# A change to a kernel

A Trainium2 kernel in Tile. Each change is traced through the code before it is run; then its result is given, and at the end why.

## The inputs

From the reference program:

~~~python
D_MODEL = 1024
BATCH = 1
SEQ = 512
DEPTH = 1
HEAD_DIM = 64
N_Q_HEADS = 8
N_KV_HEADS = 2
Q_GROUP = N_Q_HEADS // N_KV_HEADS
ATTN_WIDTH = N_Q_HEADS * HEAD_DIM
KV_WIDTH = N_KV_HEADS * HEAD_DIM
WINDOW = 128
ATTN_BLOCK = 128
ROPE_DIM = HEAD_DIM // 4
ROPE_THETA = 500000.0
N_G_HEADS = 8
G_HEAD_DIM = 64
GMLP_WIDTH = N_G_HEADS * G_HEAD_DIM
CHUNK = 128
MIX_WIDTH = ATTN_WIDTH + GMLP_WIDTH
IN_WIDTH = ATTN_WIDTH + 2 * KV_WIDTH + 2 * GMLP_WIDTH
SPLITS = (ATTN_WIDTH, ATTN_WIDTH + KV_WIDTH, ATTN_WIDTH + 2 * KV_WIDTH,
          ATTN_WIDTH + 2 * KV_WIDTH + GMLP_WIDTH)
N_EXPERTS = 32
TOP_K = 4
D_EXPERT = D_MODEL
SWIGLU_LIMIT = 7.0
SWIGLU_ALPHA = 1.702
EXPERT_BLOCK = 256
LN_EPS = 1e-5
DEEPNORM_ALPHA = (2.0 * DEPTH) ** 0.25
DEEPNORM_BETA = (8.0 * DEPTH) ** -0.25
kernel_name = "hybrid_swa_sink_gmlp_moe_deepnorm"
_first_inputs = setup_inputs
_narrow_inputs = setup_inputs
~~~

The reference program's inputs, by name, type and shape:

~~~text
x: float32 [1, 512, 1024]
positions: int32 [1, 512]
ln_in_g: float32 [1024]
ln_in_b: float32 [1024]
w_in: float32 [1, 1024, 1792]
b_in: float32 [1, 1792]
sinks: float32 [1, 8]
gn_g: float32 [1, 64]
gn_b: float32 [1, 64]
w_s: float32 [1, 8, 128, 128]
b_s: float32 [1, 8, 128]
w_out: float32 [1, 1024, 1024]
b_out: float32 [1, 1024]
ln1_g: float32 [1, 1024]
ln1_b: float32 [1, 1024]
w_router: float32 [1, 1024, 32]
b_router: float32 [1, 32]
w_gate_up: float32 [1, 32, 1024, 2048]
b_gate_up: float32 [1, 32, 2048]
w_down: float32 [1, 32, 1024, 1024]
b_down: float32 [1, 32, 1024]
ln2_g: float32 [1, 1024]
ln2_b: float32 [1, 1024]
~~~

## The kernel

This version passes the check below. Parts that the changes do not touch are left out, as marked.

~~~python
import math
from contextlib import ExitStack
import numpy as np
import concourse.bass as bass
import concourse.tile as tile
from concourse import mybir
from concourse._compat import with_exitstack
from concourse.masks import make_identity
F32 = mybir.dt.float32
F32R = mybir.dt.float32r
BF = mybir.dt.bfloat16
I32 = mybir.dt.int32
# ... lines 13 to 15 left out
OP = mybir.AluOpType
AX = mybir.AxisListType
PSUM = bass.MemoryType.PSUM
P = 128
D = 1024
S = 512
T = S // P
KT = D // P
# ... lines 24 to 26 left out
E = 32
TOPK = 4
EPS = 1e-5
ALPHA = 2.0 ** 0.25
MAGIC = 12582912.0
NEG = -1e30
# ... lines 33 to 38 stand in the diff
    m, e = math.frexp(v)
    return math.ldexp(round(math.ldexp(m, n)), e - n)
PI2 = 2.0 * math.pi
C1 = 6.28125
C2 = _bits(PI2 - C1, 11)
C3 = PI2 - C1 - C2
# ... lines 45 to 51 left out
PLAN = "L SS SS X SS SS X SS " + "L " * 17 + "SS"
@with_exitstack
def kernel_body(ctx: ExitStack, tc: tile.TileContext, x, pos, gb_in, w_in, b_in, sinks,
                      gn_g, gn_b, w_sT, b_sT, w_out, b_out, ln1_g, ln1_b, w_router, b_router,
                      w_gu, b_gu, w_dn, b_dn, ln2_g, ln2_b, out, plan=PLAN):
# ... lines 57 to 60 left out
    ring = ctx.enter_context(tc.tile_pool(name="ring", bufs=NRING_A, reuse_waits="tile"))
    split = ctx.enter_context(tc.tile_pool(name="split", bufs=NSPLIT))
    dram = ctx.enter_context(tc.tile_pool(name="dram", bufs=1, space=bass.MemoryType.DRAM))
    h1d = dram.tile([S, D], F32, name="h1d")
    keep = ctx.enter_context(tc.tile_pool(name="keep", bufs=1))
# ... lines 66 to 72 left out
    def ps_acc():
        return ps[0].tile([P, 2, 512], F32, name="acc", bufs=3)
# ... lines 75 to 80 left out
            return ring.tile(shape, F32, name="raw")
        i = turn[0]
        turn[0] = (i + 1) % (NRING_A + NRING_B)
        return rings[0 if i < NRING_A else 1][0].tile(shape, F32, name="raw")
    def load_w(src):
        raw = ring_tile([P, 4, 512])
        nc.sync.dma_start(out=raw, in_=src)
        return raw
    lo_turn = [0, 1 << 30, 3]
    def split_half(src):
        hi = split.tile([P, 2, 512], F32R, name="hi")
        lo = split.tile([P, 2, 512], F32R, name="lo")
# ... lines 93 to 99 stand in the diff
        def __init__(self):
            self.raw, self.parts, self.taken, self.done = [], {}, 0, 0
        def add(self, raw):
            self.raw.append(raw)
        def take(self, look=LOOK):
            q = self.taken
            self.taken += 1
            while self.done <= q + look and self.done < 2 * len(self.raw):
# ... lines 108 to 110 left out
            return self.parts.pop(q)
    stream = Stream()
    def neg_rsqrt(pool, dst, src, shape, scale, tag):
        w = pool.tile([P, 3] + shape, F32, name=tag, bufs=2)
        a, y, z = w[:, 0], w[:, 1], w[:, 2]
        vec = nc.vector
        vec.tensor_scalar(a, src, scale, EPS, op0=OP.mult, op1=OP.add)
        vec.tensor_scalar(y.bitcast(I32), a.bitcast(I32), 1, None, op0=OP.logical_shift_right)
        vec.tensor_scalar(y.bitcast(I32), y.bitcast(I32), -1, 1597463007, op0=OP.mult, op1=OP.add)
        vec.tensor_scalar(a, a, 0.5, None, op0=OP.mult)
        for it in range(3):
            if shape == [1]:
                vec.tensor_scalar(z, y, y, a, op0=OP.mult, op1=OP.mult)
            else:
                vec.tensor_mul(z, y, y)
                vec.tensor_mul(z, z, a)
            vec.scalar_tensor_tensor(dst if it == 2 else y, z, 1.5, y, op0=OP.subtract, op1=OP.mult)
    def finish(pool, mv, n):
        rb = pool.tile([P, 2, n], F32, name="rb%d" % n, bufs=2)
        neg_rsqrt(pool, rb[:, 0], mv[:, :, 1], [n], 1.0, "nr%d" % n)
        nc.vector.tensor_mul(rb[:, 1], mv[:, :, 0], rb[:, 0])
# ... lines 132 to 135 left out
    hn = keep.tile([P, T, D], F32, name="hn")
    with ExitStack() as pc:
        def rpool(stack, name, bufs):
            return stack.enter_context(tc.tile_pool(name=name, bufs=bufs, side="right", reuse_waits="tile"))
        pw = rpool(pc, "pw", 1)
        wk = rpool(pc, "wk", 2)
# ... lines 142 to 146 left out
        for t in range(T):
            nc.sync.dma_start(out=hn[:, t], in_=xs[:, t])
# ... lines 149 to 151 left out
        nc.gpsimd.affine_select(out=mlow, in_=ones, pattern=[[1, P]], compare_op=OP.is_ge, fill=0.0,
                                base=0, channel_multiplier=-1)
        mup = pin.tile([P, P], F32, name="mup")
        nc.gpsimd.affine_select(out=mup, in_=ones, pattern=[[-1, P]], compare_op=OP.is_gt, fill=0.0,
                                base=0, channel_multiplier=1)
        msel = pin.tile([P, P], U8, name="msel")
        tril = pin.tile([P, P], F32, name="tril")
        nc.gpsimd.affine_select(out=tril, in_=ones, pattern=[[-1, P]], compare_op=OP.is_ge, fill=0.0,
                                base=0, channel_multiplier=1)
# ... lines 161 to 170 left out
        raw_kv = ring.tile([P, 4, 512], F32, name="raw")
# ... lines 172 to 177 left out
        gbb = ring_tile([P, 4, 512]).rearrange("p a b -> p (a b)").rearrange("p (a d) -> p a d", d=D)
        for j in range(2):
            nc.sync.dma_start(out=gbb[:, j], in_=bass.AP(tensor=gb_in.tensor, offset=gb_in.offset + j * D,
                                                         ap=[[0, P], [1, D]]))
        for c in (0, 512):
            raws += [load_w(wov[:, 0:4, c:c + 512]), load_w(wov[:, 4:8, c:c + 512])]
        for raw in raws:
            stream.add(raw)
# ... lines 186 to 199 left out
        gb = pst.tile([P, 2, KT], F32, name="gb")
        nc.vector.tensor_copy(gb.rearrange("p a k -> p (a k)"), gbp[:, 0:16])
        def stats(ts):
            n = len(ts)
            mv = wk.tile([P, n, 2], F32, name="mv%d" % n)
            for i, src in enumerate(ts):
                st = wk.tile([P, 2, 6], F32, name="st")
                for j in range(2):
                    nc.vector.bn_stats(st[:, j], src[:, j * 512:(j + 1) * 512])
                nc.vector.bn_aggr(mv[:, i], st)
            return finish(wk, mv, n)
        for t in (0, 2):
            r, b = stats([hn[:, t], hn[:, t + 1]])
            for j in range(2):
                nc.vector.tensor_scalar(hn[:, t + j], hn[:, t + j], r[:, j:j + 1], b[:, j:j + 1],
                                        op0=OP.mult, op1=OP.add)
        tT = pw.tile([P, 2, KT, S], F32R, name="tT")
        def split_T(src_p, k):
            nc.scalar.copy(out=tT[:, 0, k], in_=src_p)
            nc.vector.tensor_sub(tT[:, 1, k], src_p, tT[:, 0, k])
        for k in range(KT):
            pt = ps_m()
            for t in range(T):
                nc.tensor.transpose(pt[:, t * P:(t + 1) * P], hn[:, t, k * P:(k + 1) * P], ident)
            hf = pst.tile([P, S], F32, name="hf", bufs=2)
            nc.scalar.activation(hf, pt, AF.Identity, scale=gb[:, 0, k:k + 1], bias=gb[:, 1, k:k + 1])
# ... lines 226 to 229 left out
        nc.vector.tensor_tensor(ang, posf[:, :, None].to_broadcast([P, T, 8]),
                                inv[:, None, :].to_broadcast([P, T, 8]), op=OP.mult)
# ... lines 232 to 236 left out
        def rnd(dst, src, scale):
            v.tensor_scalar(dst, src, scale, MAGIC, op0=OP.mult, op1=OP.add)
            v.tensor_scalar(dst, dst, -MAGIC, None, op0=OP.add)
        rnd(mq[:, 0], angf, 1.0 / 4096.0)
        v.scalar_tensor_tensor(trm[:, 0], mq[:, 0], -4096.0, angf, op0=OP.mult, op1=OP.add)
# ... lines 242 to 270 left out
        def proj(n):
            acc = [ps_one() for _ in range(T)]
            kk = 1024 // n
            for q in range(KT // kk):
                hi, lo = stream.take()
# ... lines 276 to 297 left out
        acc = proj(512)
# ... lines 299 to 301 left out
        acc = proj(256)
# ... lines 303 to 309 left out
        acc = None
        def attend(n):
# ... lines 312 to 325 left out
            nc.scalar.activation(qh[:, :, 0], qv, AF.Copy, scale=0.125)
            nc.vector.scalar_tensor_tensor(qh[:, :, 1], qv, 0.125, qh[:, :, 0], op0=OP.mult, op1=OP.subtract)
            qhf = qh.bitcast(F32)
            qT = att.tile([P, NQ, P], F32R, name="qT")
            for g in range(NKV):
# ... lines 331 to 334 left out
                nc.scalar.copy(out=qT[:, g * 4:g * 4 + 4], in_=pt.rearrange("p (h q) -> p h q", h=4))
            for g in range(NKV):
# ... lines 337 to 343 left out
                if n:
                    nc.scalar.copy(out=sb, in_=sp[:, :, 0:P])
                else:
                    nc.vector.memset(sb, NEG)
                nc.vector.copy_predicated(sb, msel[:, None, :].to_broadcast([P, 4, P]), sp[:, :, P:256])
# ... lines 349 to 355 left out
                for j in range(4):
                    nc.scalar.activation(sb[:, j], sb[:, j], AF.Exp, bias=sm[:, 1, j:j + 1], scale=1.0,
                                         accum_out=sm[:, 3, j:j + 1])
# ... lines 359 to 365 left out
                nc.vector.tensor_mul(pcur, ptv, mlow[:, None, :].to_broadcast([P, 4, P]))
                if n:
                    pprv = att.tile([P, 4, P], F32, name="pprv", bufs=2)
                    nc.vector.tensor_mul(pprv, ptv, mup[:, None, :].to_broadcast([P, 4, P]))
# ... lines 370 to 376 left out
                nc.vector.tensor_tensor(qk[:, n, g * 256:(g + 1) * 256].rearrange("p (h d) -> p h d", d=HD),
                                        po[:, 0:256].rearrange("p (h d) -> p h d", d=HD),
                                        sm[:, 4, :, None].to_broadcast([P, 4, HD]), op=OP.mult)
        def gate_in():
            acc = proj(512)
            for t in range(T):
                nc.vector.tensor_add(gv[:, t], acc[t], bin_t[:, 1280:1792])
                nc.scalar.activation(gv[:, t], gv[:, t], AF.Gelu)
            for t in (0, 2):
# ... lines 386 to 390 left out
                nc.vector.tensor_tensor(gt, gt, gm[:, 0, :, :, None].to_broadcast([P, 2, NQ, HD]), op=OP.subtract)
                nc.scalar.activation(sq, gt, AF.Square)
                nc.vector.reduce_sum(gm[:, 1], sq, axis=AX.X)
                neg_rsqrt(pin, gm[:, 0], gm[:, 1], [2, NQ], 1.0 / HD, "nr8")
                nc.vector.scalar_tensor_tensor(gt, gt, -1.0, gm[:, 0, :, :, None].to_broadcast([P, 2, NQ, HD]),
                                               op0=OP.mult, op1=OP.mult)
                for j in range(2):
                    eng = nc.gpsimd if t == 0 else nc.vector
                    eng.tensor_mul(gt[:, j], gt[:, j], gng[:, None, :].to_broadcast([P, NQ, HD]))
                    eng.tensor_add(gt[:, j], gt[:, j], gnb[:, None, :].to_broadcast([P, NQ, HD]))
# ... lines 401 to 407 left out
        bo = pin.tile([P, D], F32, name="bo")
        nc.gpsimd.dma_start(out=bo, in_=rows(b_out, D))
        nc.gpsimd.tensor_scalar(gbb, gbb, ALPHA, None, op0=OP.mult)
        nc.gpsimd.tensor_add(gbb[:, 1], gbb[:, 1], bo)
        for t in range(T):
            nc.gpsimd.tensor_mul(hn[:, t], hn[:, t], gbb[:, 0])
            nc.gpsimd.tensor_add(hn[:, t], hn[:, t], gbb[:, 1])
        acc = proj(512)
        for t in range(T):
            nc.vector.tensor_add(gu[:, t], acc[t], bin_t[:, 768:1280])
        for t in range(T):
            nc.scalar.activation(gu[:, t], gu[:, t], AF.Gelu)
        nc.gpsimd.affine_select(out=wst, in_=wst, pattern=[[0, NQ], [1, P]], compare_op=OP.is_ge,
                                fill=0.0, base=0, channel_multiplier=-1)
        for h in range(NQ):
# ... lines 423 to 427 left out
            nc.vector.scalar_tensor_tensor(gs, pmv, bst[:, h:h + 1], gs, op0=OP.add, op1=OP.mult)
        pa.close()
        for k in range(KT):
            pt = ps_m()
            for t in range(T):
                src = qk[:, t, k * P:(k + 1) * P] if k < 4 else gu[:, t, (k - 4) * P:(k - 3) * P]
                nc.tensor.transpose(pt[:, t * P:(t + 1) * P], src, ident)
            split_T(pt, k)
        pi.close()
        rt = ctx.enter_context(tc.tile_pool(name="rt", bufs=1, reuse_waits="tile"))
        ring_b = late.enter_context(tc.tile_pool(name="ringb", bufs=NRING_B, reuse_waits="tile"))
        rings.append((ring_b, NRING_B))
        wk2 = rpool(pc, "wk2", 2)
        l1 = [wk2.tile([P, D], F32, name="bc") for _ in range(2)]
        nc.sync.dma_start(out=l1[0], in_=rows(ln1_g, D))
        nc.sync.dma_start(out=l1[1], in_=rows(ln1_b, D))
        nc.scalar.activation(l1[0], l1[0], AF.Copy, scale=-1.0)
        wr = wk2.tile([P, KT, E], F32, name="wr", bufs=1)
        nc.sync.dma_start(out=wr, in_=w_router.rearrange("o (k p) e -> p (o k) e", p=P))
        brt = wk2.tile([P, E], F32, name="brt", bufs=1)
        nc.sync.dma_start(out=brt, in_=rows(b_router, E))
        wrh = wk2.tile([P, KT, 2, E], F32R, name="wrh", bufs=1)
        nc.scalar.copy(out=wrh[:, :, 0], in_=wr)
        nc.gpsimd.tensor_sub(wrh[:, :, 1], wr, wrh[:, :, 0])
        E2 = 2 * E
        def iota(tile_ap, n, base=0, cm=0):
            nc.gpsimd.iota(tile_ap, pattern=[[1, n]], base=base, channel_multiplier=cm,
                           allow_small_or_imprecise_dtypes=True)
        prow = rt.tile([P, 1], F32, name="prow")
        iota(prow, 1, cm=1)
        ie = rt.tile([P, E], F32, name="ie")
        iota(ie, E)
        slot1 = rt.tile([P, 2 * P], F32, name="slot1")
        nc.gpsimd.memset(slot1[:, 192:256], -1.0)
        iota(slot1[:, 0:192], 192, base=1)
        itok = rt.tile([P, S], F32, name="itok")
        iota(itok, S)
        oneb = rt.tile([P, P], BF, name="oneb")
        nc.gpsimd.memset(oneb, 1.0)
# ... lines 467 to 481 stand in the diff
        zro = rt.tile([P, E], F32, name="zro")
        nc.gpsimd.memset(zro, 0.0)
        aux = rt.tile([P, T, E, 4], F32R, name="aux")
        aux0 = rt.tile([P, T, 4], F32R, name="aux0")
        for t in range(T):
            nc.vector.tensor_copy(aux[:, t, :, 3], zro)
# ... lines 488 to 498 stand in the diff
        for q in range(2):
            hi, lo = stream.take()
            for k in (2 * q, 2 * q + 1):
                for t in range(T):
# ... lines 503 to 509 stand in the diff
            o = ps_one() if t else ps_pair("accD")[:, 0]
# ... lines 511 to 525 stand in the diff
                h = hn[:, t, c * 512:(c + 1) * 512]
                b = l1[1][:, c * 512:(c + 1) * 512]
                nc.vector.scalar_tensor_tensor(h, h, r, b, op0=OP.mult, op1=OP.add)
            nc.gpsimd.dma_start(out=h1d[t * P:(t + 1) * P, :], in_=hn[:, t])
            for c in range(2):
                pt = ps_m()
                for j in range(4):
                    k = c * 4 + j
                    nc.tensor.transpose(pt[:, j * P:(j + 1) * P], hn[:, t, k * P:(k + 1) * P], ident)
                pv = pt.rearrange("p (k q) -> p k q", k=4)
                ks = slice(c * 4, c * 4 + 4)
                nc.scalar.copy(out=hT[:, 0, ks], in_=pv)
                nc.vector.tensor_sub(hT[:, 1, ks], pv, hT[:, 0, ks])
                for k in range(c * 4, c * 4 + 4):
                    nc.tensor.matmul(pl[:, 0:2 * E], lhsT=hT[:, 0, k], rhs=wrh[:, k].rearrange("p a e -> p (a e)"),
                                     start=k == 0, stop=False)
                    nc.tensor.matmul(pl[:, 0:E], lhsT=hT[:, 1, k], rhs=wrh[:, k, 0], start=False, stop=k == KT - 1)
            lg = wk.tile([P, E], F32, name="lg")
            nc.vector.tensor_add(lg, pl[:, 0:E], brt)
            nc.vector.tensor_add(lg, lg, pl[:, E:2 * E])
            m8 = wk.tile([P, 8], F32, name="m8")
            i8 = wk.tile([P, 8], U32, name="i8")
            tk = wk.tile([P, 4, 4], F32, name="tk")
            nc.vector.max(out=m8, in_=lg)
            nc.vector.tensor_scalar(tk[:, 2, 0:1], m8[:, 0:1], -1.0, None, op0=OP.mult)
            nc.scalar.activation(tk[:, 1], m8[:, 0:4], AF.Exp, bias=tk[:, 2, 0:1], scale=1.0,
                                 accum_out=tk[:, 2, 1:2])
            nc.vector.max_index(i8, m8, lg)
            nc.vector.tensor_copy(tk[:, 0], i8[:, 0:4])
            eq = wk.tile([P, 4, E], F32, name="eq")
            for j in range(4):
                nc.vector.tensor_scalar(eq[:, j], ie, tk[:, 0, j:j + 1], tk[:, 1, j:j + 1],
                                        op0=OP.is_equal, op1=OP.mult)
            nc.vector.reduce_sum(G[:, t], eq.rearrange("p j e -> p e j"), axis=AX.X)
            nc.vector.tensor_scalar(M2[:, t, 0], G[:, t], 0.0, None, op0=OP.is_gt)
            nc.vector.reciprocal(tk[:, 2, 2:3], tk[:, 2, 1:2])
# ... lines 562 to 568 stand in the diff
    mw = late.enter_context(tc.tile_pool(name="mw", bufs=2, reuse_waits="tile"))
    words = plan.split()
    nx, nl, ns = words.count("X"), words.count("L"), 2 * words.count("SS")
    assert words[0] == "L" and nx + nl + ns == E
    nxt = {"X": 1, "L": 1 + nx, "SS": nx + nl}
    steps = []
    for i, w in enumerate(words):
        if i == 0:
            steps.append((0, "L", 0))
        elif w == "SS":
            steps += [(nxt[w], "S", 0), (nxt[w] + 1, "S", 1)]
# ... lines 580 to 584 left out
    for r, w, _ in steps:
        cap[r] = {"X": 192, "L": 128, "S": 64}[w]
    pp = ps_m()
    for t in range(T):
        o = pp[:, t * E:(t + 1) * E]
        nc.tensor.matmul(o, lhsT=before, rhs=M2[:, t, 0], start=True, stop=t == 0)
        for u in range(t):
            nc.tensor.matmul(o, lhsT=oneb, rhs=M2[:, u, 0], start=False, stop=u == t - 1)
    tab = moe.tile([P, 3, T, E], F32R, name="tab")
    tabf = tab.bitcast(F32)
    nc.vector.scalar_tensor_tensor(tab[:, 0], pp[:, 0:T * E].rearrange("p (t e) -> p t e", e=E), 1.0, M2[:, :, 0],
                                   op0=OP.add, op1=OP.mult)
    nc.vector.tensor_copy(tab[:, 1], G)
# ... lines 598 to 625 stand in the diff
        nc.vector.tensor_copy(order, po_[0:1, 0:E])
    def tables():
        trt = mw.tile([E, 3, S], F32R, name="y", bufs=1)
        for j in range(3):
            pg = ps_m()
            for t in range(T):
                nc.tensor.transpose(pg[0:E, t * P:(t + 1) * P], tabf[:, j, t], ident)
            nc.vector.tensor_copy(trt[:, j], pg[0:E])
            yield
        pg = ps_m()
        for j in range(3):
            for t in range(T):
                nc.tensor.matmul(pg[:, (j * T + t) * E:(j * T + t + 1) * E], lhsT=trt[:, j, t * P:(t + 1) * P],
# ... lines 639 to 644 left out
        capr = mw.tile([P, E], F32, name="capr", bufs=1)
# ... lines 646 to 649 left out
        gover = mw.tile([P, T, E], F32, name="sh", bufs=1)
        nc.vector.tensor_tensor(gover, vpos, capr[:, None, :].to_broadcast([P, T, E]), op=OP.is_gt)
        ovs = mw.tile([P, E], F32, name="capr2", bufs=1)
# ... lines 653 to 656 left out
        ovt = mw.tile([1, 1], F32, name="ovt", bufs=1)
        nc.vector.reduce_sum(ovt, pg[0:1, 0:E], axis=AX.X)
        nc.vector.tensor_copy(over[:, E:E + 1], ovt)
        gsum = mw.tile([P, T, E], F32, name="oh", bufs=1)
        nc.gpsimd.tensor_add(gsum, aux.bitcast(F32)[:, :, :, 1], aux.bitcast(F32)[:, :, :, 2])
        nc.gpsimd.tensor_mul(gover, gover, gsum)
        nc.gpsimd.dma_start(out=god, in_=gover)
        yield
    def residual():
        wdn = mw.tile([3 * E, S], F32R, name="sh", bufs=1)
# ... lines 667 to 673 stand in the diff
        for j, a in enumerate((1, 1, 2)):
            nc.gpsimd.tensor_copy(gl[:, :, j], tabf[:, a])
        pg = ps_m()
        for t in range(T):
            nc.tensor.transpose(pg[0:3 * E, t * P:(t + 1) * P], gl[:, t].rearrange("p a e -> p (a e)"), ident)
        nc.vector.tensor_copy(wdn, pg[0:3 * E])
        for t in range(T):
            for c in range(2):
                pg = ps_m()
                nc.tensor.matmul(pg, lhsT=wdn[:, t * P:(t + 1) * P], rhs=bdn[:, c * 512:(c + 1) * 512],
                                 start=True, stop=True)
                h = hn[:, t, c * 512:(c + 1) * 512]
                nc.vector.scalar_tensor_tensor(h, h, ALPHA, pg, op0=OP.mult, op1=OP.add)
# ... lines 687 to 697 left out
    def fetch(i, j):
        e = expert(i)
        raw = ring_tile([P, 4, 512])
        sel = e if i == 0 else bass.ds(e, 1)
        if j < 8:
            c, k = divmod(j, 4)
            src = guv[0, e, k, :, :, c] if i == 0 else guv[0, sel, k, :, :, c].rearrange("o p q g j -> p (o q) g j")
            nc.sync.dma_start(out=raw.rearrange("p (q g) j -> p q g j", g=2), in_=src)
        else:
            src = dnv[0, e, j - 8] if i == 0 else dnv[0, sel, j - 8].rearrange("o p n -> p (o n)")
            nc.sync.dma_start(out=raw.rearrange("p a b -> p (a b)"), in_=src)
        stream.add(raw)
    def fetch_cols(i, c):
        raw = ring_tile([P, 4, 512])
        for j in range(2):
            src = dnv[0, bass.ds(expert(i), 1), 2 + j].rearrange("o p (q d) -> p (o q) d", q=2)
            nc.sync.dma_start(out=raw[:, 2 * j:2 * j + 2], in_=src[:, :, c * 512:(c + 1) * 512])
        stream.add(raw)
    XT, XG, SL, YH = {}, {}, {}, {}
    def prep(u):
        r, off, pair = u
        first = u == (0, 0, False)
        oh = mw.tile([P, T, P], F32R, name="oh", bufs=1)
        wq = 64 if pair and not off else P
        for q in range(P // wq):
            for t in range(T):
                nc.vector.tensor_scalar(oh[:, t, q * wq:(q + 1) * wq], slot1[:, off:off + wq],
                                        tabf[:, 0, t, 0:1] if first else vpos[:, t, r + q:r + q + 1], None,
                                        op0=OP.is_equal)
# ... lines 727 to 729 left out
        for t in range(T):
            nc.tensor.matmul(pa[:, 0:na], lhsT=oh[:, t],
                             rhs=aux0[:, t] if first else aux[:, t, r:r + na // 4].rearrange("p r a -> p (r a)"),
                             start=t == 0, stop=t == T - 1)
        sl = mw.tile([P, 4], F32, name="sl", bufs=5)
        idx = mw.tile([P, 1], I32, name="idx", bufs=2)
        for q in range(P // wq):
            h = slice(q * wq, q * wq + wq)
# ... lines 738 to 741 left out
        xg = mw.tile([P, D], F32, name="xg", bufs=1)
# ... lines 743 to 746 left out
    def prep_t(u):
        pair = u[2]
        xg = XG.pop(u)
        xT = mw.tile([P, KT, 2, P], F32R, name="xT")
        XT[u] = xT
        for c in range(2):
# ... lines 753 to 756 left out
            split_pair(xT, c, pt, pair)
# ... lines 758 to 761 left out
    def split_pair(dst, c, pt, pair):
        ks = slice(c * 4, c * 4 + 4)
        if pair:
            pv = pt.rearrange("p (k m s) -> p k m s", k=4, m=2)
            dv = dst[:, ks].rearrange("p k m (a s) -> p k m a s", a=2)
            nc.scalar.copy(out=dv[:, :, :, 0], in_=pv)
            nc.vector.tensor_sub(dv[:, :, :, 1], pv, dv[:, :, :, 0])
        else:
            pv = pt.rearrange("p (k s) -> p k s", k=4)
            nc.scalar.copy(out=dst[:, ks, 0], in_=pv)
            nc.vector.tensor_sub(dst[:, ks, 1], pv, dst[:, ks, 0])
    def scatter(u):
        sh = mw.tile([P, S], F32R, name="sh", bufs=1)
        nc.vector.tensor_scalar(sh, itok, SL[u][:, 0:1], None, op0=OP.is_equal)
        y = YH[u]
        n = 64 if u[2] and u[1] else P
        for t in range(T):
            for c in range(2):
# ... lines 780 to 782 left out
                h = hn[:, t, c * 512:(c + 1) * 512]
                nc.vector.tensor_add(h, h, pt)
                yield
    side = []
    clock = [0]
    def pump():
        clock[0] += 1
        for ent in side:
            if ent[1] <= clock[0]:
                try:
                    ent[1] = clock[0] + (next(ent[0]) or 0)
                except StopIteration:
                    side.remove(ent)
                    return pump()
                return
    def drain(g):
        for _ in g:
            pass
    def drain_all():
        while side:
            drain(side.pop(0)[0])
    def chain(gs):
        for g in gs:
            yield from g
    def units(i):
        r, w, m = steps[i]
        if w == "X":
            return [(r, 0, False), (r, P, True)]
# ... lines 811 to 824 stand in the diff
    routing()
    drain(prep_t((0, 0, False)))
    side += [[tables(), 0], [residual(), 0]]
    NS = len(steps)
    seq = []
    for i in range(NS):
# ... lines 831 to 837 left out
    def fetch_next():
        if todo:
            i, j = todo.pop(0)
# ... lines 841 to 843 left out
                fetch_cols(i, j - 10)
    for _ in range(12):
        fetch_next()
    state = {}
    def begin(i):
        r, w, m = steps[i]
# ... lines 850 to 856 stand in the diff
    for i in range(NS):
        groups += [u for u in units(i) if u not in groups]
    def load_group(u):
        n = groups.index(u)
        if u not in XG:
# ... lines 862 to 866 left out
    def plan_prep(i, ph):
        if i + 1 >= NS:
            return
        w, (_, w1, m1) = steps[i][1], steps[i + 1]
        if w1 == "S" and m1 == 1:
            return
        nu = units(i + 1)
        if ph == "A" and w != "X":
            side.insert(1 if i == 0 else 0, [load_group(nu[0]), 0])
        if ph == "D0":
            if w == "X":
                side.insert(0, [load_group(nu[0]), 0])
            if w1 == "X":
                side.insert(0, [load_group(nu[1]), 0])
    def swiglu(i, accs, c):
        r, w, m = steps[i]
        st = state[i]
        for u, acc in zip(st["us"], accs):
            pair = u[2]
            n_ = 64 if pair else P
            g = mw.tile([P, 2, 512], F32, name="sg")
            if pair:
                nc.scalar.copy(out=g[0:64], in_=acc[64:128])
                nc.vector.tensor_add(g[0:64], g[0:64], acc[0:64])
                ga, ua = g[0:64, 0], g[0:64, 1]
            else:
                ga, ua = acc[:, 0], acc[:, 1]
            nc.vector.tensor_scalar(g[0:n_, 0], ga, 7.0, None, op0=OP.min)
            nc.scalar.activation(g[0:n_, 0], g[0:n_, 0], AF.Gelu_apprx_sigmoid)
# ... lines 896 to 913 stand in the diff
    def phase_up(i, c):
        st = state[i]
        m = steps[i][2]
# ... lines 917 to 931 stand in the diff
            else:
                pump()
        while waiting["pend"]:
            waiting["pend"].pop(0)()
        swiglu(i, accs, c)
    def phase_down(i, half):
        st = state[i]
        m = steps[i][2]
        while half and st["pend"]:
            st["pend"].pop(0)()
        if half == 0:
            st["dn"] = [ps_acc() for _ in st["us"]]
            if i == NS - 1:
                st["dn"].append(ps_acc())
        for k in range(half * 4, half * 4 + 4):
            if k % 2 == 0:
                fetch_next()
# ... lines 949 to 955 stand in the diff
    def settle():
        while scat:
            ent = scat.pop()
            if ent in side:
                side.remove(ent)
                drain(ent[0])
    def output(i, u, a, y, c, ys):
        m = steps[i][2]
        h = slice(0, P)
        if u[2]:
            h, o = slice(m * 64, m * 64 + 64), slice(64 - m * 64, 128 - m * 64)
            nc.scalar.copy(out=ys[h, c], in_=a[o])
            nc.vector.tensor_add(ys[h, c], ys[h, c], a[h])
            a = ys[:, c]
        gcol = SL[u][h, 1:2]
# ... lines 971 to 977 stand in the diff
            YH[u] = mw.tile([P, 2, 2, 512], F32R, name="y", bufs=1)
        return YH[u]
    def outputs(i):
        for u, a in zip(state[i]["us"], state[i]["dn"]):
            output(i, u, a, y_tile(i, u), slice(0, 2), ys_tile(u))
            if steps[i][1:] != ("S", 0):
                scat.append([scatter(u), 0])
                side.append(scat[-1])
        state.pop(i - 1, None)
    ov = out.rearrange("o (t p) d -> p (o t) d", p=P)
    def norm_params():
        gb2 = ring.tile([P, 4, 512], F32, name="raw").rearrange("p a b -> p (a b)").rearrange("p (a d) -> p a d", d=D)
        nc.sync.dma_start(out=gb2[:, 0], in_=rows(ln2_g, D))
        nc.sync.dma_start(out=gb2[:, 1], in_=rows(ln2_b, D))
        nc.gpsimd.tensor_scalar(gb2[:, 0], gb2[:, 0], -1.0, None, op0=OP.mult)
        return gb2
    def norm_out(sums, gb2):
        q = rt.tile([P, 2, T], F32, name="q2")
        zs = [ring.tile([P, 4, 512], F32, name="raw") for _ in range(2)]
        z = [zs[t // 2].rearrange("p a b -> p (a b)")[:, t % 2 * D:t % 2 * D + D] for t in range(T)]
        for t in range(T):
            m = q[:, 0, t:t + 1]
            nc.vector.tensor_scalar(m, sums[:, t, 0:1], sums[:, t, 1:2], -1.0 / D, op0=OP.add, op1=OP.mult)
            junk = ps_acc().rearrange("p a b -> p (a b)")
            nc.scalar.activation(junk, hn[:, t], AF.Square, bias=m, scale=1.0, accum_out=q[:, 1, t:t + 1])
        for ts in ((0, 1), (2, 3)):
            for t in ts:
                if t:
                    nc.vector.scalar_tensor_tensor(z[t], hn[:, t], q[:, 0, t:t + 1], gb2[:, 0], op0=OP.add, op1=OP.mult)
            r = q[:, 1, ts[0]:ts[0] + 2]
            neg_rsqrt(rt, r, r, [2], 1.0 / D, "nrz")
            if not ts[0]:
                nc.vector.tensor_mul(q[:, 0, 0:1], q[:, 0, 0:1], q[:, 1, 0:1])
                nc.scalar.activation(z[0], hn[:, 0], AF.Identity, scale=q[:, 1, 0:1], bias=q[:, 0, 0:1])
                nc.gpsimd.tensor_mul(z[0], z[0], gb2[:, 0])
                nc.gpsimd.tensor_add(z[0][:, 0:512], z[0][:, 0:512], gb2[:, 1, 0:512])
        for t in (1, 2, 3):
            nc.vector.scalar_tensor_tensor(z[t], z[t], q[:, 1, t:t + 1], gb2[:, 1], op0=OP.mult, op1=OP.add)
            nc.sync.dma_start(out=ov[:, t], in_=z[t])
        nc.vector.tensor_add(z[0][:, 512:D], z[0][:, 512:D], gb2[:, 1, 512:D])
        nc.scalar.dma_start(out=ov[:, 0], in_=z[0])
    def ending():
        i = NS - 1
        st = state[i]
        u, m = st["us"][0], steps[i][2]
        while st["pend"]:
            st["pend"].pop(0)()
        drain_all()
        gb2 = norm_params()
        sh = mw.tile([P, S], F32R, name="sh", bufs=1)
        nc.vector.tensor_scalar(sh, itok, SL[u][:, 0:1], None, op0=OP.is_equal)
        acc, y, ys = st["dn"], y_tile(i, u), ys_tile(u)
        n = 64 if u[2] and u[1] else P
        sums = rt.tile([P, T, 2], F32, name="sum2")
        def place(t, c):
            pt = ps_m()
            for j in range(2):
                nc.tensor.matmul(pt, lhsT=sh[0:n, t * P:(t + 1) * P], rhs=y[0:n, j, c], start=j == 0, stop=j == 1)
            h = hn[:, t, c * 512:(c + 1) * 512]
            nc.vector.scalar_tensor_tensor(h, pt, 1.0, h, op0=OP.mult, op1=OP.add, accum_out=sums[:, t, c:c + 1])
        for c in range(2):
# ... lines 1039 to 1045 stand in the diff
                place(t, 0)
        for t in range(T):
            place(t, 1)
        norm_out(sums, gb2)
    for i, ph in seq:
        if ph == "A":
            begin(i)
        if ph in ("A", "D0"):
# ... lines 1054 to 1057 left out
        if i == NS - 1 and ph == "D0":
            lo_turn[1] = lo_turn[0]
# ... lines 1060 to 1063 left out
        if ph == "D0":
            left = [e for e in side if e not in scat]
            for ent in left:
                side.remove(ent)
                drain(ent[0])
# ... lines 1069 to 1072 left out
    some = nc.values_load(over[0:1, E:E + 1], min_val=0, max_val=S * TOPK)
    with tc.If(some > 0), ExitStack() as po:
        ob = po.enter_context(tc.tile_pool(name="ob", bufs=1))
        ow = po.enter_context(tc.tile_pool(name="ow", bufs=2))
        xa = ob.tile([P, 2, KT, S], F32R, name="xa")
        ha = ob.tile([P, 2, KT, S], F32R, name="ha")
        for t in range(T):
            xt = ow.tile([P, D], F32, name="xt")
            nc.sync.dma_start(out=xt, in_=h1d[t * P:(t + 1) * P, :])
            for k in range(KT):
# ... lines 1083 to 1088 left out
        with tc.For_i(0, E, 1) as rv:
            more = nc.values_load(over[0:1, bass.ds(rv, 1)], min_val=0, max_val=S)
            with tc.If(more > 0):
# ... lines 1092 to 1094 left out
                def dense(src, c, k, raw_src, accs):
                    raw = ow.tile([P, 512], F32, name="raw2")
                    nc.sync.dma_start(out=raw.rearrange("p (g j) -> p g j", j=raw_src.shape[-1]), in_=raw_src)
                    hi = ow.tile([P, 512], F32R, name="hi2")
                    lo = ow.tile([P, 512], F32R, name="lo2")
                    nc.scalar.copy(out=hi, in_=raw)
                    nc.vector.tensor_sub(lo, raw, hi)
                    for t in range(T):
                        o = accs[t // 2][:, t % 2]
                        a, b = (src[:, j, k, t * P:(t + 1) * P] for j in range(2))
                        nc.tensor.matmul(o, lhsT=a, rhs=hi, start=k == 0, stop=False)
                        nc.tensor.matmul(o, lhsT=a, rhs=lo, start=False, stop=False)
                        nc.tensor.matmul(o, lhsT=b, rhs=hi, start=False, stop=k == KT - 1)
                for c in range(4):
                    br = ow.tile([P, 2, 256], F32, name="br")
                    nc.sync.dma_start(out=br, in_=b_gu[0, bass.ds(ev, 1)].rearrange("o (g c j) -> o g c j", g=2, c=4)[
                        :, :, c].to_broadcast([P, 2, 256]))
                    accs = [ps_acc(), ps_acc()]
                    for k in range(KT):
                        dense(xa, c, k, gun[0, bass.ds(ev, 1), k, :, :, c].rearrange("o p g j -> p (o g) j"), accs)
                    for t in range(T):
# ... lines 1116 to 1120 left out
                        nc.vector.scalar_tensor_tensor(g[:, 1], g[:, 1], 1.0, g[:, 0], op0=OP.add, op1=OP.mult)
# ... lines 1122 to 1125 left out
                        ks, ts = slice(2 * c, 2 * c + 2), slice(t * P, (t + 1) * P)
                        nc.scalar.copy(out=ha[:, 0, ks, ts], in_=pv)
                        nc.vector.tensor_sub(ha[:, 1, ks, ts], pv, ha[:, 0, ks, ts])
                for c in range(2):
                    accs = [ps_acc(), ps_acc()]
                    for k in range(KT):
                        dense(ha, c, k, dnn[0, bass.ds(ev, 1), k, :, c].rearrange("o p j -> p o j"), accs)
                    for t in range(T):
                        h = hn[:, t, c * 512:(c + 1) * 512]
                        nc.vector.scalar_tensor_tensor(h, accs[t // 2][:, t % 2], gcol[:, t:t + 1], h,
                                                       op0=OP.mult, op1=OP.add)
        sums = ob.tile([P, T, 2], F32, name="sums")
        nc.vector.reduce_sum(sums, hn.rearrange("p t (c d) -> p t c d", c=2), axis=AX.X)
        norm_out(sums, norm_params())
_OUT = (1, 512, 1024)
def _layout(i):
    i = {k: np.asarray(v) for k, v in i.items()}
    a = {
        "x": i["x"], "pos": i["positions"].reshape(T, P).T,
        "gb_in": np.concatenate([i["ln_in_g"].reshape(KT, P), i["ln_in_b"].reshape(KT, P)]),
# ... lines 1146 to 1148 left out
        "w_router": i["w_router"], "b_router": i["b_router"], "w_gu": i["w_gate_up"], "b_gu": i["b_gate_up"],
# ... lines 1150 to 1165 left out
~~~

## The check

Each version is built for the chip and then run in the instruction-level simulator with its race detector on. The run must end, and the outputs must be finite and agree with the reference within bounds. A version can fail by a data race, a semaphore race, a deadlock, NaN or inf, wrong values, a read of memory that it has not written, or a refusal by the build. The simulator fills memory that was never written with NaN and refuses most reads of bytes that still belong to an earlier tile. Tile gives a tile its slot at its first write; tiles of one tag take their slots in the order in which the code first writes them, while other ready work may be reordered; a deadlock over slots is found when the kernel is built.

## Change 1, to the kernel above

~~~diff
--- before.py
+++ after.py
@@ -33,6 +33,8 @@
 NRING_A = 3
 NRING_B = 4
 NSPLIT = 6
+FM = 23
+NPOOL = 6
 LOOK = 4
 INV_FREQ = [float(v) for v in np.float32(500000.0) ** (-np.arange(0, 16, 2, dtype=np.float32) / np.float32(16))]
 def _bits(v, n):
@@ -93,7 +95,7 @@
         nc.scalar.copy(out=hi, in_=src)
         lo_turn[0] += 1
         late_ = lo_turn[0] - lo_turn[1]
-        eng = nc.gpsimd if (lo_turn[0] % 3 == 0 if late_ < 0 else late_ == lo_turn[2]) else nc.vector
+        eng = nc.gpsimd if 0 <= lo_turn[0] - FM < NPOOL or (lo_turn[0] % 3 == 0 if late_ < 0 else late_ == lo_turn[2]) else nc.vector
         eng.tensor_sub(lo, src, hi)
         return hi, lo
     class Stream:
@@ -467,15 +469,17 @@
         before = rt.tile([P, P], BF, name="before")
         nc.gpsimd.affine_select(out=before, in_=oneb, pattern=[[1, P]], compare_op=OP.is_gt, fill=0.0,
                                 base=0, channel_multiplier=-1)
-        mhalf = rt.tile([E2, 2, P], F32, name="mhalf")
+        mhalf = rt.tile([P, 2, P], F32, name="mhalf")
         nc.gpsimd.memset(mhalf, 1.0)
         nc.gpsimd.memset(mhalf[:, 1, 64:P], 0.0)
-        base = rt.tile([E2, E], F32, name="base")
-        nc.vector.tensor_scalar(base, ie[0:E2], -1.0, float(E - 1), op0=OP.mult, op1=OP.add)
+        base = rt.tile([P, E], F32, name="base")
+        nc.vector.tensor_scalar(base, ie, -1.0, float(E - 1), op0=OP.mult, op1=OP.add)
         nc.vector.memset(base[:, 0:1], 1.0e6)
-        tmpc = rt.tile([E2, 3], F32, name="tmpc")
-        nc.vector.tensor_scalar(tmpc[:, 0:1], prow[0:E2], float(E), float(-E), op0=OP.is_ge, op1=OP.mult)
-        nc.vector.tensor_add(tmpc[:, 0:1], tmpc[:, 0:1], prow[0:E2])
+        tmpc = rt.tile([P, 4], F32, name="tmpc")
+        nc.vector.tensor_copy(tmpc[:, 0:1], prow)
+        for j in range(1, 4):
+            nc.vector.tensor_scalar(tmpc[:, 3:4], prow, float(j * E), float(-E), op0=OP.is_ge, op1=OP.mult)
+            nc.vector.tensor_add(tmpc[:, 0:1], tmpc[:, 0:1], tmpc[:, 3:4])
         nc.vector.tensor_scalar(tmpc[:, 1:2], tmpc[:, 0:1], 0.0, 1.0e6 - (E - 1), op0=OP.is_equal, op1=OP.mult)
         nc.vector.tensor_scalar(tmpc[:, 2:3], tmpc[:, 0:1], -1.0, float(E - 1), op0=OP.mult, op1=OP.add)
         nc.vector.tensor_add(tmpc[:, 2:3], tmpc[:, 2:3], tmpc[:, 1:2])
@@ -488,11 +492,10 @@
             nc.vector.tensor_scalar(aux[:, t, :, 0], zro, prow, float(t * P), op0=OP.add, op1=OP.add)
             nc.vector.tensor_copy(aux0[:, t, 3:4], zro[:, 0:1])
             nc.vector.tensor_scalar(aux0[:, t, 0:1], zro[:, 0:1], prow, float(t * P), op0=OP.add, op1=OP.add)
-        bt = rt.tile([E2, 2 * D], F32R, name="bt")
-        braw = wk2.tile([E2, 2 * D], F32, name="braw", bufs=1)
-        for j in range(2):
-            nc.sync.dma_start(out=braw[j * E:(j + 1) * E], in_=b_gu[0])
-        hst = wk2.tile([P, T, 2, 6], F32, name="hst", bufs=1)
+        bt = rt.tile([P, D], F32R, name="bt")
+        braw = wk2.tile([P, D], F32, name="braw", bufs=1)
+        for j in range(4):
+            nc.sync.dma_start(out=braw[j * E:(j + 1) * E], in_=b_gu[0, :, j // 2 * D:j // 2 * D + D])
         acc = [ps_one() for _ in range(T)]
         def first_half(t, k, hi, lo):
             three(acc[t], t, k, hi[:, k % 2], lo[:, k % 2], k == 0, k == KT - 1)
@@ -503,7 +506,7 @@
                     first_half(t, k, hi, lo)
         sp2 = [stream.take(5 - q) for q in range(6)]
         G = keep.tile([P, T, E], F32, name="G")
-        M2 = rt.tile([P, T, 2, E], BF, name="M2")
+        M2 = rt.tile([P, T, 4, E], BF, name="M2")
         for t in range(T):
             for k in range(4, KT):
                 first_half(t, k, *sp2[(k - 4) // 2])
@@ -511,15 +514,16 @@
             for k in range(KT):
                 hi, lo = sp2[2 + k // 2]
                 three(o, t, k, hi[:, k % 2], lo[:, k % 2], k == 0, k == KT - 1)
+            q = wk2.tile([P, 4], F32, name="q1")
             for c, a in enumerate((acc[t], o)):
                 h = hn[:, t, c * 512:(c + 1) * 512]
-                nc.vector.tensor_add(h, a, h)
-                nc.vector.bn_stats(hst[:, t, c], h)
-            mv = wk.tile([P, 1, 2], F32, name="mv1")
-            nc.vector.bn_aggr(mv[:, 0], hst[:, t])
-            nc.vector.scalar_tensor_tensor(hn[:, t], hn[:, t], mv[:, 0, 0:1], l1[0], op0=OP.subtract, op1=OP.mult)
-            r = mv[:, 0, 1:2]
-            neg_rsqrt(wk, r, r, [1], 1.0, "nr1")
+                nc.vector.scalar_tensor_tensor(h, a, 1.0, h, op0=OP.mult, op1=OP.add, accum_out=q[:, c:c + 1])
+            nc.vector.tensor_scalar(q[:, 2:3], q[:, 0:1], q[:, 1:2], -1.0 / D, op0=OP.add, op1=OP.mult)
+            junk = wk2.tile([P, D], BF, name="junk", bufs=1)
+            r = q[:, 3:4]
+            nc.scalar.activation(junk, hn[:, t], AF.Square, bias=q[:, 2:3], scale=1.0, accum_out=r)
+            nc.vector.scalar_tensor_tensor(hn[:, t], hn[:, t], q[:, 2:3], l1[0], op0=OP.add, op1=OP.mult)
+            neg_rsqrt(wk, r, r, [1], 1.0 / D, "nr1")
             hT = wk2.tile([P, 2, KT, P], F32R, name="hT", bufs=1)
             pl = o
             for c in range(2):
@@ -562,7 +566,8 @@
             nc.vector.tensor_scalar(G[:, t], G[:, t], tk[:, 2, 2:3], None, op0=OP.mult)
             if t == 1:
                 nc.scalar.copy(out=bt, in_=braw)
-                nc.gpsimd.tensor_sub(bt[E:E2], braw[E:E2], bt[E:E2])
+                for j in (1, 3):
+                    nc.gpsimd.tensor_sub(bt[j * E:(j + 1) * E], braw[j * E:(j + 1) * E], bt[j * E:(j + 1) * E])
     psp.close()
     ps[0] = ctx.enter_context(tc.tile_pool(name="ps", bufs=1, space=PSUM, reuse_waits="tile"))
     moe = late.enter_context(tc.tile_pool(name="moe", bufs=1, reuse_waits="tile"))
@@ -598,28 +603,28 @@
     nc.vector.tensor_sub(tab[:, 2], G, tab[:, 1])
     nc.vector.tensor_copy(aux0[:, :, 1:3], tabf[:, 1:3, :, 0].rearrange("p a t -> p t a"))
     vpos = moe.tile([P, T, E], F32, name="vpos")
-    perm = moe.tile([E2, E], F32, name="perm")
+    perm = moe.tile([P, E], F32, name="perm")
     permr = moe.tile([E, E], F32R, name="permr")
     order = keep.tile([1, E], I32, name="order")
     over = keep.tile([1, E + 1], I32, name="over")
     god = dram.tile([P, T, E], F32, name="god")
     def routing():
-        nc.vector.tensor_copy(M2[:, :, 1], M2[:, :, 0])
+        nc.vector.tensor_copy(M2[:, :, 1:4], M2[:, :, 0:1].to_broadcast([P, T, 3, E]))
         pc_ = ps_m()
         for t in range(T):
-            nc.tensor.matmul(pc_[0:E2, 0:1], lhsT=M2[:, t].rearrange("p a e -> p (a e)"), rhs=oneb[:, 0:1],
+            nc.tensor.matmul(pc_[:, 0:1], lhsT=M2[:, t].rearrange("p a e -> p (a e)"), rhs=oneb[:, 0:1],
                              start=t == 0, stop=t == T - 1)
         pr_ = ps_m()
         for t in range(T):
-            nc.tensor.matmul(pr_[0:E2, 0:E], lhsT=oneb[:, 0:E2], rhs=M2[:, t, 0], start=t == 0, stop=t == T - 1)
-        cc = moe.tile([E2, 2], F32, name="cc")
-        nc.vector.tensor_copy(cc[:, 0:1], pc_[0:E2, 0:1])
+            nc.tensor.matmul(pr_[:, 0:E], lhsT=oneb, rhs=M2[:, t, 0], start=t == 0, stop=t == T - 1)
+        cc = moe.tile([P, 2], F32, name="cc")
+        nc.vector.tensor_copy(cc[:, 0:1], pc_[:, 0:1])
         nc.vector.scalar_tensor_tensor(cc[:, 1:2], cc[:, 0:1], float(E), tmpc[:, 2:3], op0=OP.mult, op1=OP.add)
-        rowk = moe.tile([E2, E], F32, name="rowk")
-        nc.vector.scalar_tensor_tensor(rowk, pr_[0:E2, 0:E], float(E), base, op0=OP.mult, op1=OP.add)
+        rowk = moe.tile([P, E], F32, name="rowk")
+        nc.vector.scalar_tensor_tensor(rowk, pr_[:, 0:E], float(E), base, op0=OP.mult, op1=OP.add)
         nc.vector.tensor_scalar(rowk, rowk, cc[:, 1:2], None, op0=OP.is_gt)
         nc.vector.reduce_sum(cc[:, 0:1], rowk, axis=AX.X)
-        nc.vector.tensor_scalar(perm, ie[0:E2], cc[:, 0:1], None, op0=OP.is_equal)
+        nc.vector.tensor_scalar(perm, ie, cc[:, 0:1], None, op0=OP.is_equal)
         nc.vector.tensor_copy(permr, perm[0:E])
         po_ = ps_m()
         nc.tensor.matmul(po_[0:1, 0:E], lhsT=prow[0:E], rhs=perm[0:E], start=True, stop=True)
@@ -667,7 +672,7 @@
         braw = mw.tile([3 * E, D], F32, name="sg")
         for j in range(3):
             nc.gpsimd.dma_start(out=braw[j * E:(j + 1) * E], in_=b_dn[0])
-        bdn = mw.tile([3 * E, D], F32R, name="hT")
+        bdn = mw.tile([3 * E, D], F32R, name="y", bufs=1)
         nc.scalar.copy(out=bdn, in_=braw)
         nc.vector.tensor_sub(bdn[E:E2], braw[E:E2], bdn[E:E2])
         gl = mw.tile([P, T, 3, E], F32, name="oh", bufs=1)
@@ -811,14 +816,14 @@
         if w == "L":
             return [(r, 0, False)]
         return [(r - m, 0, True)]
-    def mms(outs, src, pair, m, k, hs, ls, first, last):
+    def mms(outs, src, pair, hs, ls, first, last):
         for o, h, l in zip(outs, hs, ls):
-            st = src[:, k, m if pair else 0]
+            st = src[0]
             nc.tensor.matmul(o, lhsT=st, rhs=h, start=first, stop=False)
             nc.tensor.matmul(o, lhsT=st, rhs=l, start=False, stop=last and pair)
         if not pair:
             for o, h in zip(outs, hs):
-                nc.tensor.matmul(o, lhsT=src[:, k, 1], rhs=h, start=False, stop=last)
+                nc.tensor.matmul(o, lhsT=src[1], rhs=h, start=False, stop=last)
     first = prep((0, 0, False))
     next(first)
     next(first)
@@ -850,7 +855,7 @@
         us = units(i)
         sels = {}
         for pair in sorted({u[2] for u in us}):
-            sels[pair] = mw.tile([E2, P], F32R, name="sel%d" % pair, bufs=1)
+            sels[pair] = mw.tile([P, P], F32R, name="sel%d" % pair, bufs=1)
             nc.vector.tensor_scalar(sels[pair], mhalf[:, int(pair)], perm[:, r:r + 1], None, op0=OP.mult)
         state[i] = dict(us=us, sels=sels, pend=[], hT={}, dn=None)
     groups = []
@@ -896,18 +901,13 @@
             nc.vector.tensor_scalar(g[0:n_, 1], ua, 7.0, -7.0, op0=OP.min, op1=OP.max)
             nc.vector.scalar_tensor_tensor(g[0:n_, 1], g[0:n_, 1], 1.0, g[0:n_, 0], op0=OP.add, op1=OP.mult)
             def tr(u=u, g=g, pair=pair, n_=n_):
-                if u not in st["hT"]:
-                    if w == "S" and m == 1:
-                        st["hT"][u] = state[i - 1]["hT"][u]
-                    else:
-                        st["hT"][u] = mw.tile([P, KT, 2, P], F32R, name="hT")
                 pt = ps_m()
                 for j in range(4):
                     nc.tensor.transpose(pt[:, j * n_:(j + 1) * n_], pick(g[0:n_, 1], j), ident[0:n_, 0:n_])
-                ks = slice(c * 4, c * 4 + 4)
                 pv = pt[:, 0:4 * n_].rearrange("p (k s) -> p k s", k=4)
-                d = st["hT"][u]
-                hi, lo = (d[:, ks, m, 0:64], d[:, ks, m, 64:128]) if pair else (d[:, ks, 0], d[:, ks, 1])
+                d = [mw.tile([P, 4, P], F32R, name="hT%d" % c, bufs=3) for _ in range(1 if pair else 2)]
+                st["hT"][u, c] = d
+                hi, lo = (d[0][:, :, 0:64], d[0][:, :, 64:128]) if pair else d
                 nc.scalar.copy(out=hi, in_=pv)
                 nc.vector.tensor_sub(lo, pv, hi)
             st["pend"].append(tr)
@@ -917,15 +917,15 @@
         accs = [ps_acc() for _ in st["us"]]
         for u, a in zip(st["us"], accs):
             for g in range(2):
-                nc.tensor.matmul(a[:, g], lhsT=st["sels"][u[2]], rhs=bt[:, g * D + c * 512:g * D + (c + 1) * 512],
-                                 start=True, stop=False)
+                nc.tensor.matmul(a[:, g], lhsT=st["sels"][u[2]][g * E2:(g + 1) * E2],
+                                 rhs=bt[g * E2:(g + 1) * E2, c * 512:(c + 1) * 512], start=True, stop=False)
         waiting = st if c else state.get(i - 1, {"pend": []})
         for k in range(KT):
             if k % 2 == 0:
                 fetch_next()
             hi, lo = stream.take()
             for u, a in zip(st["us"], accs):
-                mms([a[:, 0], a[:, 1]], XT[u], u[2], m, k, [hi[:, 0], hi[:, 1]], [lo[:, 0], lo[:, 1]],
+                mms([a[:, 0], a[:, 1]], [XT[u][:, k, m if u[2] else j] for j in range(2)], u[2], [hi[:, 0], hi[:, 1]], [lo[:, 0], lo[:, 1]],
                     False, k == KT - 1)
             if k >= 3 and waiting["pend"]:
                 waiting["pend"].pop(0)()
@@ -949,7 +949,7 @@
             hi, lo = stream.take()
             for u, a in zip(st["us"], st["dn"]):
                 b = st["dn"][1] if i == NS - 1 else a
-                mms([a[:, 0], b[:, 1]], st["hT"][u], u[2], m, k, [hi[:, 0], hi[:, 1]], [lo[:, 0], lo[:, 1]],
+                mms([a[:, 0], b[:, 1]], [h[:, k % 4] for h in st["hT"][u, k // 4]], u[2], [hi[:, 0], hi[:, 1]], [lo[:, 0], lo[:, 1]],
                     k == 0, k == KT - 1)
             pump()
     scat = []
@@ -971,7 +971,7 @@
         nc.scalar.activation(y[h, 0, c], a[h], AF.Copy, scale=gcol)
         nc.vector.scalar_tensor_tensor(y[h, 1, c], a[h], gcol, y[h, 0, c], op0=OP.mult, op1=OP.subtract)
     def ys_tile(u):
-        return mw.tile([P, 2, 512], F32, name="ys", bufs=1) if u[2] else None
+        return mw.tile([P, 2, 512], F32, name="sg") if u[2] else None
     def y_tile(i, u):
         if steps[i][1:] != ("S", 1):
             settle()
@@ -1039,7 +1039,7 @@
             for k in range(4, KT):
                 if k % 2 == 0:
                     hi, lo = stream.take()
-                mms([acc[c][:, c]], st["hT"][u], u[2], m, k, [hi[:, k % 2]], [lo[:, k % 2]], False, k == KT - 1)
+                mms([acc[c][:, c]], [h[:, k % 4] for h in st["hT"][u, k // 4]], u[2], [hi[:, k % 2]], [lo[:, k % 2]], False, k == KT - 1)
         for c in range(2):
             output(i, u, acc[c][:, c:c + 1], y, slice(c, c + 1), ys)
             for t in range(1 - c) if not c else range(1, T):
~~~

### Trace

1. Hunks, in order.
 - `FM = 23`, `NPOOL = 6`: in `split_half`, turns 23 to 28 put `lo` on gpsimd.
 - `mhalf`, `base`, `tmpc` grow from 64 to 128 partitions, and `tmpc` gains column 3.
 - `bt`, `braw`: [64, 2048] becomes [128, 1024], filled by four DMAs. `hst` goes.
 - `M2`: two planes become four.
 - LayerNorm `ln1`: `bn_stats` gives way to `accum_out` sums in `q1`, a Square into `junk` (BF), and scale 1/D.
 - `bt` low parts: rows 32:64 and 96:128.
 - `routing()`, `perm`, `cc`, `rowk`: 128 rows.
 - `bdn`: tag `hT` becomes tag `y`, bufs=1.
 - `mms` takes its stationary operands as a list.
 - `sel%d` has 128 rows, and the bias matmul uses 64-row halves.
 - `hT` is split into tags `hT0` and `hT1`, bufs=3.
 - `ys` (bufs=1) becomes tag `sg` (pool default, bufs=2).

2. gpsimd `lo`. Operands are `raw`, `hi` and `lo`, all SBUF. Neither 23 to 28 nor the old rule reaches PSUM. `Stream` hands out the pair after both writes are traced, so Tile's dependencies order it. Closed.

3. `tmpc`. Column 0 starts as p, and each j in 1..3 subtracts 32 where p >= 32j. p=31 gives 31, p=64 gives 0, p=127 gives 31. Column 3 is written before each read. For expert 0, column 2 is 31 + 1e6 - 31 = 1e6, equal to `base[:, 0:1]`, so the tie test `is_gt` stays false on the diagonal. Correct.

4. `bt`. j=0,1 load `b_gu` columns 0:1024, and j=2,3 load 1024:2048. Rows 0:32 and 64:96 keep the rounded value; rows 32:64 and 96:128 receive the remainder. The bias matmul reads rows g*64:(g+1)*64, columns c*512, the same values as old column g*D + c*512. Can the two row tiles (start 0 and 64) collide? The Trainium skill's PSUM page says different row tiles may not access one bank at once. Here g=0 writes `a[:, 0]` and g=1 writes `a[:, 1]`, each 2 KiB, so they are separate banks. The following matmuls span all 128 rows and share rows with either tile. Starts 0 and 64 are legal.

5. `M2` and `routing`. Plane 0 is written in the t loop; planes 1:4 come from a [P, 4, 1, 32] view broadcast to 3. lhsT is [128, 128], output `pc_[:, 0:1]` has 128 rows. `pr_` is [128, 32] from `lhsT=oneb`. `perm` row p repeats expert p mod 32, and `permr` and `po_` still take 0:E. Values are unchanged.

6. LayerNorm. `q[:, 0:1]` and `q[:, 1:2]` hold the two half sums, and column 2 is -(sum)/1024 = -mean. Square with that bias sums into column 3 in fp32 although `junk` is BF: the Trainium skill's activation-table page says that the accumulator adds fp32 results. Then (h - mean) * (-g). `neg_rsqrt` flips sign three times and gives -rsqrt, so the product is positive. The in-place write of `hn` follows the ACT read by a tracked WAR. In bytes, `junk` adds 2048, `braw` and `bt` each drop 4096, `M2` adds 512. Space shrinks.

7. `bdn` in tag `y`. `trt` has that one slot. Can `residual()` begin while `trt` is live? `side` starts as tables, residual; `pump` takes the first ready entry, and for i == 0 `load_group` goes in at index 1. So tables finishes first. `residual` is drained by the `ph == "D0"` block before any `outputs`, which is where `y_tile` first claims `y`. No overlap.

8. `hT0`/`hT1`. X needs two tiles for its full unit and one for its pair, three per c. D0 reads `k // 4` = 0, D1 reads 1, and `k % 4` walks 0..3. The pair layout, hi in 0:64 and lo in 64:128, feeds `src[0]` as before. S with m == 1 now has its own tiles. Each c's tiles are last read before the next step's transposes for that c. Sound.

9. `ys` in `sg`, two slots. Which `sg` tiles are live at `outputs(i)`? `swiglu` allocates one `g` per unit, and `tr` holds it until popped. The order of phases is built in left-out lines 831 to 837, so it must be inferred. Printed evidence: `waiting = st if c else state.get(i - 1, ...)` pops step i-1's pending transposes during A(i), which is useless if D1(i-1) precedes A(i), since `while half and st["pend"]` would have emptied them. Also, `side` is drained at D0, when `plan_prep` has queued the units of i+1, so A(i+1) is ready directly after D0(i). Both point to A(i), D1(i-1), B(i), D0(i).

10. Counting under that order at S(m=1) followed by X (the plan has `SS SS X`). A(X) runs `swiglu(i+1, accs, 0)` with two units: `g0` and `g1` fill both `sg` slots. Their `tr` closures are popped only in B(X), at `k >= 3`. Next D1(S) and `outputs(S)` request `ys`, a third `sg` tile. Its first write, `nc.scalar.copy(out=ys[h, c], in_=a[o])`, must wait for `g0`.

11. Could the scheduler simply run the transposes early? ACT or PE work that is ready may be moved. B(X) needs two `acc` tiles of three, with S's `dn` holding one, so its matmuls can go. But at k = 0, 1, 2 of B(X) `pump()` runs. `plan_prep(X, "A")` inserts nothing as `w == "X"`, and other work was drained at D0, so the entry is `scatter(u)` of S. It writes a `pt` that needs `y`, which is computed from `ys`. The transposes of `g0` need their own `pt = ps_m()`, later in code. Scatter's allocation is in left-out lines 780 to 782; `place` does the same job with `ps_m()`. If it is the same tag, first writes go in code order.

12. Cycle: `ys` waits for `g0`'s transposes; they wait behind scatter's `pt`; that matmul waits for `y`; `y` waits for `ys`. Formerly `ys` had its own slot and this cycle did not exist. Opposite cases: X followed by S leaves one pending `g` plus `ys`, two tiles, which fits; L steps ask for no `ys`.

13. Remaining: in `ending`, `pend` is emptied before `ys_tile`, so `sg` is free there. `residual`'s `braw` is consumed at its start.

14. Weighing: arithmetic, shapes, banks and space hold. The one fault found is slot pressure on `sg`, met when slots are assigned, ahead of any value. It rests on an inferred phase order and scatter's tag, both well supported by printed lines. The forecast is a deadlock over slots; were the phases sequential instead, the version would pass.

Verdict before the run: it deadlocks (chance of passing: 36 in 100).

### Result

The version deadlocked.

~~~text
DeadlockException: Deadlock detected!
Tile sh_4483 (needed by I-4484, InstTensorScalarPtr from kernel.py::780) is waiting for a slot of tag 'sh' (without tag= or offset=, a tile's tag is its name) of pool 'mw' (bufs=1); all of that tag's slots are held by sh_4042.
Tile oh_4741 (needed by I-4742, InstTensorScalarPtr from kernel.py::729) is waiting for a slot of tag 'oh' (without tag= or offset=, a tile's tag is its name) of pool 'mw' (bufs=1); all of that tag's slots are held by oh_4264.
Tile sg_4015 (needed by I-4016, InstTensorCopy from kernel.py::967) is waiting for a slot of tag 'sg' (without tag= or offset=, a tile's tag is its name) of pool 'mw' (bufs=2); all of that tag's slots are held by sg_3967, sg_3972.
Tile sel1_4684 (needed by I-4685, InstTensorScalarPtr from kernel.py::859) is waiting for a slot of tag 'sel1' (without tag= or offset=, a tile's tag is its name) of pool 'mw' (bufs=1); all of that tag's slots are held by sel1_4302.
Tile sel0_6797 (needed by I-6798, InstTensorScalarPtr from kernel.py::859) is waiting for a slot of tag 'sel0' (without tag= or offset=, a tile's tag is its name) of pool 'mw' (bufs=1); all of that tag's slots are held by sel0_5634.
Tile hi_4250 (needed by I-4252, InstTensorCopy from kernel.py::95) is waiting for a slot of tag 'hi' (without tag= or offset=, a tile's tag is its name) of pool 'split' (bufs=6); all of that tag's slots are held by hi_4111, hi_4133, hi_4153, hi_4171, hi_4205, hi_4227.
Tile raw_4109 (needed by I-4110, InstDMACopy from kernel.py::710) is waiting for a slot of tag 'raw' (without tag= or offset=, a tile's tag is its name) of pool 'ring' (bufs=3); all of that tag's slots are held by raw_3869, raw_3907, raw_4066.
If the tiles on a line above must be live at the same time, raise bufs= for their tag or give some of them another tag.
  line 1162, in kernel: with tile.TileContext(nc) as tc:
~~~

## Trying a fix

Steps 10 and 12 found this: `sg_4015`, needed by the copy at line 967, is `ys`; `sg_3967` and `sg_3972`, which hold both `sg` slots, fit the two `g` tiles of X. A repair can give `ys` a slot that no pending `g` can hold; its former tag does.

~~~diff
--- before.py
+++ after.py
@@ -972,5 +972,5 @@
         nc.vector.scalar_tensor_tensor(y[h, 1, c], a[h], gcol, y[h, 0, c], op0=OP.mult, op1=OP.subtract)
     def ys_tile(u):
-        return mw.tile([P, 2, 512], F32, name="sg") if u[2] else None
+        return mw.tile([P, 2, 512], F32, name="ys", bufs=1) if u[2] else None
     def y_tile(i, u):
         if steps[i][1:] != ("S", 1):
~~~

With its own slot, `ys` no longer waits for the transposes of X, so `y`, the scatter and the later transposes can follow. The slot costs 4096 bytes per partition in `mw`. The split of `hT` went from 16384 to 12288 bytes, so `mw` still stays 4096 below the passing kernel. A fault hidden behind the deadlock, in the shared `y` slot or in values, is the remaining risk; the trace's counts speak against it. Chance of passing: 90 in 100.

The patched version passed the check.

The run confirms that a separate `ys` slot cures the deadlock in the check; the patched version was not run on a chip. It does not name the tag behind which X's transposes waited. The patch gives up one part of the change, `ys` sharing `sg`, and the 4096 bytes per partition which that saved. The gpsimd turns, 128-row tables, `hT0`/`hT1` split and `bdn` in `y` stay, none proven alone. The separate slot is not the only possible mend: by the count in step 10, a third `sg` slot, which the message also suggests, would hold `ys` beside the two pending `g` tiles for the same 4096 bytes. That version was not run.

## Why change 1 failed

The deciding rule is slot ownership: a tile waiting for a slot of a full tag can start only when an earlier tile's last use is done, and that use must not depend on the waiting tile. It comes from the message's wording, together with the first-write order stated with the check. Before the change, `name="ys", bufs=1` protected these lines, because no pending `tr` closure could hold that slot. That the scatter's PSUM tile stands before the transposes' tiles in one tag is likely, not shown.

On a chip. The build stops while the instructions are being ordered, so no program exists and nothing reaches a chip.

The trace in hindsight. The forecast was right. Steps 9 and 10 decided it and hold: the ids and the passing run of the patched version bear them out. Step 9 inferred the phase order around left-out lines, and steps 11 and 12 assumed the scatter's PSUM tag. The first inference fits the ids. The second remains likely but not shown: the scatter's lines are left out, and the message shows no PSUM tag. The claim in step 12 that X followed by S fits in `sg` stays untested, since the patched version takes `ys` out of that tag.

To carry over. When a temporary is moved into another tile's tag, count that tag's live tiles at every request in phase order, for every pair of neighbouring steps. Tiles that deferred closures still hold count too. A full tag alone only makes the new tile wait; it deadlocks where no holder can be released before work that itself needs the new tile.
